# A change to a kernel

A Trainium2 kernel in raw Bass. Each change is traced through the code before it is run; then its result is given, and at the end why.

## The inputs

From the reference program:

~~~python
D_MODEL = 1024
BATCH = 1
SEQ = 1024
DEPTH = 1
HEAD_DIM = 64
POOL_WINDOWS = (2, 4, 8, 16)
POOL_GROUP = 64
POOL_WIDTH = POOL_GROUP * len(POOL_WINDOWS)
ATTN_CONFIGS = ((128, 1), (512, 4), (2048, 16))
HEADS_PER_GROUP = 4
N_ATTN_HEADS = HEADS_PER_GROUP * len(ATTN_CONFIGS)
ATTN_WIDTH = N_ATTN_HEADS * HEAD_DIM
MIX_WIDTH = POOL_WIDTH + ATTN_WIDTH
IN_PROJ_WIDTH = POOL_WIDTH + 3 * ATTN_WIDTH
ATTN_BLOCK = 64
PEER_HEADS = 8
PEER_N_KEYS = 128
PEER_N_EXPERTS = PEER_N_KEYS * PEER_N_KEYS
PEER_HALF = 128
PEER_QUERY_DIM = 2 * PEER_HALF
PEER_TOPK = 16
PEER_CHUNK = 128
RMS_EPS = 1e-6
NEG_INF = -1e30
kernel_name = "hybrid_pool_dilated_alibi_peer_block"
_drawn_inputs = setup_inputs
def setup_inputs(seed: int = 0) -> dict:
    key = jax.random.key(seed)
    ks = jax.random.split(key, 12)
    f32 = jnp.float32
    x = jax.random.normal(ks[0], (BATCH, SEQ, D_MODEL), f32)
    g_mix = 1.0 + 0.02 * jax.random.normal(ks[1], (DEPTH, D_MODEL), f32)
    w_in = jax.random.normal(ks[2], (DEPTH, D_MODEL, IN_PROJ_WIDTH), f32) * D_MODEL ** -0.5
    w_pool = jax.random.normal(ks[3], (DEPTH, len(POOL_WINDOWS), POOL_GROUP, POOL_GROUP), f32) * POOL_GROUP ** -0.5
    pool_scale = 1.0 + 0.02 * jax.random.normal(ks[4], (DEPTH, POOL_WIDTH), f32)
    w_out = jax.random.normal(ks[5], (DEPTH, MIX_WIDTH, D_MODEL), f32) * MIX_WIDTH ** -0.5
    g_ffn = 1.0 + 0.02 * jax.random.normal(ks[6], (DEPTH, D_MODEL), f32)
    w_peer_q = jax.random.normal(ks[7], (DEPTH, D_MODEL, PEER_HEADS * PEER_QUERY_DIM), f32) * D_MODEL ** -0.5
    peer_subkeys = jax.random.normal(ks[8], (DEPTH, PEER_HEADS, 2, PEER_N_KEYS, PEER_HALF), f32) * PEER_HALF ** -0.5
    peer_u = jax.random.normal(ks[9], (DEPTH, PEER_N_EXPERTS, D_MODEL), f32) * D_MODEL ** -0.5
    peer_v = jax.random.normal(ks[10], (DEPTH, PEER_N_EXPERTS, D_MODEL), f32) * PEER_HEADS ** -0.5
    g_final = 1.0 + 0.02 * jax.random.normal(ks[11], (D_MODEL,), f32)
    return {"x": x, "g_mix": g_mix, "w_in": w_in, "w_pool": w_pool, "pool_scale": pool_scale,
            "w_out": w_out, "g_ffn": g_ffn, "w_peer_q": w_peer_q, "peer_subkeys": peer_subkeys,
            "peer_u": peer_u, "peer_v": peer_v, "g_final": g_final}
def setup_inputs(seed=0):
    import zlib
    import numpy as np
    out = dict(_drawn_inputs(seed))
    spreads = {}
    factors = {'g_mix': 3.025, 'pool_scale': 9.841, 'g_final': 7.991, 'g_ffn': 8.0}
    for name, (base, spread) in spreads.items():
        noise = np.random.default_rng([zlib.crc32(name.encode()), seed]).standard_normal(out[name].shape)
        drawn = base * np.exp(spread * noise) if base else spread * noise
        out[name] = __import__('jax').numpy.asarray(drawn.astype(out[name].dtype))
    for name, factor in factors.items():
        out[name] = (out[name] * factor).astype(out[name].dtype)
    return out
~~~

## The kernel

This version passes the check below. Parts that the changes do not touch are left out, as marked.

~~~python
import concourse.bass as bass
from concourse import mybir
from contextlib import ExitStack
F32 = mybir.dt.float32
F32R = mybir.dt.float32r
U32 = mybir.dt.uint32
ALU = mybir.AluOpType
ACT = mybir.ActivationFunctionType
AX = mybir.AxisListType
P = 128
D = 1024
S = 1024
KC = D // P
NT = S // P
HALF = 512
DH = 64
GROUPS = 3
DIL = (1, 4, 16)
NRES = DIL
SPAN = 64
# ... lines 21 to 23 left out
NK = 128
FAR = 3.0e38
IN_PIECES = 2 + 6 * GROUPS
OUT_PIECES = KC
Q_PIECES = 2 * PH
W_OUT0 = IN_PIECES
# ... lines 30 to 34 left out
HT = (4, DT - 4)
# ... lines 36 to 38 left out
GR = 4
# ... lines 40 to 42 left out
A2_BODIES = U_STEPS - STRIPS
B0 = A_BODIES + A2_BODIES
C0 = B0 + STRIPS
V_STEPS1 = BODIES - C0
# ... lines 47 to 52 stand in the diff
        return [(r * SPAN, SPAN) for r in range(NRES[2])]
    length = S // NRES[g]
    out = []
    for r in range(NRES[g]):
        for x in range(length // P + 1):
            lo, hi = max(x * P - SPAN, 0), min(x * P + SPAN, length)
            out.append((r * length + lo, hi - lo))
    return out
def window(g, b):
    if g == 2:
        return b * P, 0, P, [(b, P)]
    per = S // NRES[g] // P
    r, x = b // per, b % per
    lo = SPAN if x == 0 else 0
    hi = 2 * P - SPAN if x == per - 1 else 2 * P
    return b * P - SPAN + lo, lo, hi - lo, [(r * (per + 1) + x, P - lo), (r * (per + 1) + x + 1, hi - P)]
def by_residue(ap, g, r0, nr, l0, nl):
    n = NRES[g]
    return ap.rearrange("p (l r) -> p r l", r=n)[:, r0:r0 + nr, l0:l0 + nl]
def build(nc, x, g_mix, w_in, w_pool, pool_scale, w_out, g_ffn, w_q, subkeys, u, u_rows, v, g_final,
          ident_c, iota_c, bias01_c, bias2_c, sel_c, edge_c, inv_c, out):
    ctx = ExitStack()
    with ctx:
        base = (nc.sbuf_base + 63) // 64 * 64
        def at(name, kb, shape, dt=F32):
            return nc.alloc_sbuf_tensor_at(name, shape, dt, offset=base + int(kb * 1024))
        def sem(name):
            return ctx.enter_context(nc.semaphore(name))
        h_hi = at("h_hi", 0, [P, KC, S], F32R)
        h_lo = at("h_lo", 32, [P, KC, S], F32R)
        xs = at("xs", 64, [P, NT, D])
        ot = at("ot", 64, [P, 2 * GROUPS, S])
        pmix = at("pmix", 88, [P, 2, S])
        w_raw = at("w_raw", 96, [P, 2, 1024])
        w_hi = at("w_hi", 104, [P, 2, 1024], F32R)
        w_lo = at("w_lo", 112, [P, 2, 1024], F32R)
# ... lines 89 to 100 stand in the diff
        inv = at("inv", 127.8125, [P, 2])
        xn = at("xn", 128, [P, 2, D])
        bias01 = at("bias01", 128, [P, 8, 2 * P])
        bias2 = at("bias2", 136, [P, 4, P])
        qt = [at(f"qt{s}", 138 + 28 * s, [P, 2, S]) for s in range(2)]
        kt = [at(f"kt{s}", 146 + 28 * s, [P, 2, S]) for s in range(2)]
        vt = [at(f"vt{s}", 154 + 28 * s, [P, 12, 4 * DH]) for s in range(2)]
        sc = at("sc", 194, [P, 2, 2, 2 * P])
        pr = at("pr", 198, [P, 2, 2, 2 * P])
        pt = at("pt", 202, [P, 2, 4, P])
        PADW = S + 16
# ... lines 112 to 122 stand in the diff
        ix1 = at("ix1", 162, [P, NT, PH, 2, TOP], U32)
        ix1f = at("ix1f", 170, [P, NT, PH, 2, TOP])
        cand = at("cand", 178, [P, PH, TOP * TOP])
        eq = at("eq", 186, [P, PH, TOP, TOP])
# ... lines 127 to 137 left out
        rows = at("rows", 182, [P, GR, D])
# ... lines 139 to 147 left out
        v_hi = at("v_hi", 64, [P, VJ, D], F32R)
        v_lo = at("v_lo", 80, [P, VJ, D], F32R)
        a_hi = at("a_hi", 96, [P, VJ, HALF], F32R)
        a_lo = at("a_lo", 104, [P, VJ, HALF], F32R)
        prod = at("prod", 112, [P, 2, HALF])
        zero = at("zero", 116, [P, HALF], F32R)
        y = at("y", 138, [P, NT, D])
        yo = at("yo", 170, [P, 2, D])
        bank = [ctx.enter_context(nc.psum_tensor(f"bank{k}", [P, HALF], F32)) for k in range(8)]
        act_d = nc.dram_tensor("act_d", [NK, P, DS], F32).ap()
        g_d = nc.dram_tensor("g_d", [STRIPS, P, NK, TW], F32).ap()
# ... lines 159 to 164 stand in the diff
        raw_in = [sem("raw_in0"), sem("raw_in1")]
        hi_done = sem("hi_done")
        lo_done = sem("lo_done")
# ... lines 168 to 174 left out
        pj_done = sem("pj_done")
        pj_free = sem("pj_free")
# ... lines 177 to 179 left out
        pool_ev = sem("pool_ev")
        qk_done = sem("qk_done")
        s_done = sem("s_done")
# ... lines 183 to 185 left out
        pv_done = sem("pv_done")
        ot_ev = sem("ot_ev")
        st_done = sem("st_done")
        st_ev = sem("st_ev")
        al_st = sem("al_st")
        al_e = sem("al_e")
        bc_done = sem("bc_done")
        bc_mul = sem("bc_mul")
        mx_hi = sem("mx_hi")
        mx_lo = sem("mx_lo")
# ... lines 196 to 242 left out
        def bcast_row(row):
            return bass.AP(tensor=row.tensor, offset=row.offset, ap=[[0, P]] + [list(a) for a in row.ap[-1:]])
        PIECE_BANKS = [2, 4]
        for g in range(GROUPS):
            for _ in range(4):
                PIECE_BANKS.append(PIECE_BANKS[-1] + 2)
            PIECE_BANKS += [PIECE_BANKS[-1] + len(v_tiles(g))] * 2
        PJ_G = [PIECE_BANKS[2 + 6 * g + 5] for g in range(GROUPS)]
        PJ_IN = PIECE_BANKS[-1]
# ... lines 252 to 257 stand in the diff
            sp.dma_start(gain[:, :], bcast_row(g_mix)).then_inc(gain_in, 16)
# ... lines 259 to 265 stand in the diff
                        sp.dma_start(dst, src).then_inc(cst_in, 16)
            def load_piece(n, src):
                if n >= 2:
                    sp.wait_ge(lo_done, n - 1)
                sp.dma_start(w_raw[:, n % 2, :], src).then_inc(raw_in[n % 2], 16)
            for n in range(IN_PIECES):
                load_piece(n, win_d[n])
                if n == 2:
                    sp.wait_ge(xt_done, LO_BANKS)
                    sp.dma_start(bias01[:, :, :], bias01_c).then_inc(bias_in, 16)
                    sp.dma_start(bias2[:, :, :], bias2_c).then_inc(bias_in, 16)
# ... lines 277 to 282 stand in the diff
                if i < 2:
                    load_piece(W_Q0 + i, wq_d[i])
            for i in range(NT):
# ... lines 286 to 318 left out
            def loads(hf, it, s):
                sp.dma_start(v_raw[:, s, :, :], v[bass.ds(it * (2 * VJ) + VJ * s, VJ), :, :]
                             .rearrange("j p d -> p j d")).then_inc(v_in[s], 16)
                t0, n = hf * HALF, HT[hf] * P
# ... lines 323 to 348 left out
        def _(pool):
            def lower(n, dst, hi):
                pool.wait_ge(hi_done, n + 1)
                nc.gpsimd.tensor_tensor(dst, w_raw[:, n % 2, :], hi, ALU.subtract).then_inc(lo_done, 1)
# ... lines 353 to 359 stand in the diff
                pool.wait_ge(hi_done, it * 2 + (W_U0 + s + 1))
                nc.gpsimd.tensor_tensor(w_lo[:, s, :], w_raw[:, s, :], w_hi[:, s, :],
                                        ALU.subtract).then_inc(lo_done, 1)
# ... lines 363 to 390 left out
            for hf in range(2):
                with pool.Fori(0, NG2) as it:
                    for s in range(2):
                        for j in range(VJ):
# ... lines 395 to 398 left out
                            nc.gpsimd.tensor_tensor(v_lo[:, j, :], v_raw[:, s, j, :], v_hi[:, j, :],
                                                    ALU.subtract).then_inc(vl_done, 1)
# ... lines 401 to 403 left out
        def _(act):
            def upper(n, dst):
                act.wait_ge(raw_in[n % 2], 16 * (n // 2 + 1))
                nc.scalar.activation(dst, w_raw[:, n % 2, :], ACT.Copy).then_inc(hi_done, 1)
            def upper_slot(n, m):
                if m >= 2:
                    act.wait_ge(pj_done, PIECE_BANKS[m - 2])
                upper(n, w_hi[:, n % 2, :])
            def norm_stats(k, i):
# ... lines 413 to 415 left out
                nc.scalar.activation(xn[:, i % 2, :], xs[:, i, :], ACT.Square,
                                     accum_out=ss[:, k, i:i + 1]).then_inc(ss_done, 1)
                act.wait_ge(rs_done, 2 * n + 1)
                nc.scalar.activation(std[:, k, i:i + 1], rstd[:, k, i:i + 1], ACT.Sqrt).then_inc(std_done, 1)
            def norm_upper(k, i):
                for c in range(2):
                    n = k * LO_BANKS + 2 * i + c
                    act.wait_ge(xt_done, n + 1)
                    nc.scalar.activation(h_hi[:, 4 * c:4 * c + 4, i * P:(i + 1) * P],
                                         bank[(4 if k else 0) + (2 * i + c) % 4][:, :]
                                         .rearrange("p (k t) -> p k t", k=4), ACT.Copy).then_inc(hh_done, 1)
# ... lines 427 to 435 left out
            def take(dst, src_of, scale=1.0):
                n = pj[0]
                act.wait_ge(pj_done, n + 1)
                nc.scalar.activation(dst, src_of(bank[n % 4]), ACT.Copy, scale=scale).then_inc(pj_free, 1)
# ... lines 440 to 445 left out
            def exps(g, k):
                n = g * UNITS + k
                c, b = k // NT, k % NT
                _, lo, w, _ = window(g, b)
                for e in range(2):
                    if e == 0:
                        act.wait_ge(s_done, 2 * n + 2)
# ... lines 453 to 458 left out
            def projections(g):
# ... lines 460 to 462 left out
                if g == 2:
                    act.wait_ge(pv_done, UNITS)
                for q in range(4):
                    n = 2 + 6 * g + q
                    dst = (qt if q < 2 else kt)[g % 2][:, q % 2, :].rearrange("p (r l) -> p r l", r=n_res)
# ... lines 468 to 473 left out
                for j, (_, rows) in enumerate(v_tiles(g)):
                    dst = vt[0][SPAN * (j % 2):SPAN * (j % 2) + rows, j // 2, :] if g == 2 else vt[g][0:rows, j, :]
                    take(dst, lambda b: b[0:rows, 0:4 * DH])
# ... lines 477 to 481 left out
            for _ in projections(0):
                pass
            for g in range(1, GROUPS):
# ... lines 485 to 512 stand in the diff
                act.wait_ge(x1_done, 2 * i + 2)
                norm_stats(1, i)
                if i:
# ... lines 516 to 528 left out
            def chunk(it, s, first, ahead):
# ... lines 530 to 535 left out
                if ahead:
                    act.wait_ge(raw_in[s], it * 16 + 16 * (W_U0 // 2 + 2))
                    nc.scalar.activation(w_hi[:, s, :], w_raw[:, s, :], ACT.Copy).then_inc(hi_done, 1)
# ... lines 539 to 548 left out
            def strip(it, s2, first):
                if not first:
                    act.wait_ge(g_out[s2], it * 16)
                for s in range(2):
                    for q in range(4):
                        n = 4 * s + q
                        act.wait_ge(gp_done, it * 16 + (8 * s2 + n + 1))
                        nc.scalar.activation(g_st[:, s2, :, 4 * n:4 * n + 4],
                                             bank[4 + n % 2][:, :].rearrange("p (t j) -> p j t", t=4),
                                             ACT.Copy).then_inc(gs_done, 1)
# ... lines 559 to 573 left out
            def upper_v(hf, it, s, j, first):
# ... lines 575 to 579 left out
                nc.scalar.activation(v_hi[:, j, :], v_raw[:, s, j, :], ACT.Copy).then_inc(vh_done, 1)
                act.wait_ge(pd_done, it * (2 * VJ) + (n + 1))
                n = HT[hf] * P
                nc.scalar.activation(a_hi[:, j, 0:n], prod[:, j % 2, 0:n], ACT.Copy).then_inc(ah_done, 1)
# ... lines 584 to 591 left out
            for i in range(NT):
# ... lines 593 to 598 left out
                nc.scalar.activation(yo[:, i % 2, :], y[:, i, :] if i < DT else ya[:, :], ACT.Square,
                                     accum_out=ss[:, 2, i:i + 1]).then_inc(ss_done, 1)
                act.wait_ge(rs_done, 2 * (2 * NT + i) + 1)
                nc.scalar.activation(std[:, 2, i:i + 1], rstd[:, 2, i:i + 1], ACT.Sqrt).then_inc(std_done, 1)
        @block.vector
        def _(dve):
            V = nc.vector
            def norm_scale(k, i, src, dst, done):
                n = k * NT + i
                dve.wait_ge(ss_done, n + 1)
                V.tensor_scalar(rstd[:, k, i:i + 1], ss[:, k, i:i + 1], 1.0 / D, EPS, ALU.mult,
                                ALU.add).then_inc(rs_done, 1)
                dve.wait_ge(std_done, n + 1)
                V.reciprocal(rstd[:, k, i:i + 1], std[:, k, i:i + 1]).then_inc(rs_done, 1)
                dve.wait_ge(rs_done, 2 * n + 2)
                V.scalar_tensor_tensor(out=dst, in0=src, scalar=rstd[:, k, i:i + 1], in1=gain[:, :],
                                       op0=ALU.mult, op1=ALU.mult).then_inc(done, 1)
            def norm_lower(k, i):
                for c in range(2):
                    n = k * LO_BANKS + 2 * i + c
                    dve.wait_ge(hh_done, n + 1)
                    cols = slice(i * P, (i + 1) * P)
                    V.tensor_tensor(h_lo[:, 4 * c:4 * c + 4, cols],
                                    bank[(4 if k else 0) + (2 * i + c) % 4][:, :].rearrange("p (k t) -> p k t", k=4),
                                    h_hi[:, 4 * c:4 * c + 4, cols], ALU.subtract).then_inc(hl_done, 1)
            dve.wait_ge(gain_in, 16)
            for i in range(NT):
                norm_scale(0, i, xs[:, i, :], xn[:, i % 2, :], xn_done)
                if i:
# ... lines 628 to 639 stand in the diff
                step(V.tensor_tensor(pb_[:, 0:n1], pp[:, c, 0:n1], pp[:, c, 1:n1 + 1], ALU.add))
                if c == 0:
                    step(V.tensor_tensor(pa[64:128, 0, 0:n2], pb_[64:128, 0:n2], pb_[64:128, 2:n2 + 2], ALU.add))
                    parts = ((0, 64, pb_[0:64, 7:7 + S]), (64, 128, pa[64:128, 0, 6:6 + S]))
                else:
                    step(V.tensor_tensor(pa[:, 1, 0:n2], pb_[:, 0:n2], pb_[:, 2:n2 + 2], ALU.add))
                    step(V.tensor_tensor(pb_[:, 0:n4], pa[:, 1, 0:n4], pa[:, 1, 4:n4 + 4], ALU.add))
                    step(V.tensor_tensor(pa[64:128, 1, 0:n8], pb_[64:128, 0:n8], pb_[64:128, 8:n8 + 8], ALU.add))
                    parts = ((0, 64, pb_[0:64, 4:4 + S]), (64, 128, pa[64:128, 1, 0:S]))
                for a, b, sums in parts:
                    dst = pmix[a:b, c, :]
# ... lines 651 to 654 left out
            for c in range(2):
                for hf in range(2):
                    n = 2 * c + hf
                    dve.wait_ge(pool_mm, n + 1)
                    V.tensor_scalar(pmix[:, c, hf * HALF:(hf + 1) * HALF], bank[6 + n % 2][:, :],
                                    pscale[:, c:c + 1], None, ALU.mult).then_inc(pool_ev, 1)
            def scores(g, k):
                n = g * UNITS + k
                c, b = k // NT, k % NT
                _, lo, w, _ = window(g, b)
                dve.wait_ge(qk_done, n + 1)
                if n >= 2:
# ... lines 667 to 673 stand in the diff
                n = g * UNITS + k
                dve.wait_ge(pt_done, n + 1)
                if n >= 2:
                    dve.wait_ge(pv_done, n - 1)
                tiles = window(g, k % NT)[3]
                for j, (_, rows) in enumerate(tiles):
                    src = bank[6][0:rows, :].rearrange("p (e j q) -> p e j q", e=2, j=2)[:, :, j, :]
                    dst = pt[0:rows, n % 2, :, :].rearrange("p (e j) q -> p e j q", e=2)[:, :, j, :]
                    ins = V.tensor_copy(dst, src)
                ins.then_inc(pt_ev, 1)
            def attn_out(g, k):
                n = g * UNITS + k
                c, b = k // NT, k % NT
                dve.wait_ge(pv_done, n + 1)
                per = S // NRES[g]
                if per >= P:
                    dst = by_residue(ot[:, 2 * g + c, :], g, b * P // per, 1, b * P % per, P)
# ... lines 691 to 745 stand in the diff
                V.tensor_tensor(h_lo[:, 2 + n // 2, cols], ot[:, n // 2, cols], h_hi[:, 2 + n // 2, cols],
                                ALU.subtract).then_inc(mx_lo, 1)
            dve.wait_ge(gain_in, 32)
            for i in range(NT):
                dve.wait_ge(x_in[i], 32)
                for hf in range(2):
                    n = 2 * i + hf
                    dve.wait_ge(op_done, n + 1)
                    cols = slice(hf * HALF, (hf + 1) * HALF)
                    V.tensor_tensor(xs[:, i, cols], bank[n % 4][:, :], xs[:, i, cols], ALU.add).then_inc(x1_done, 1)
# ... lines 756 to 765 left out
            for hp in range(Q_PIECES):
                h, half = hp // 2, hp % 2
                for q in range(2):
                    n = 2 * hp + q
                    dve.wait_ge(sc_done, n + 1)
                    src = [bank[4 + n % 4][:, t * NK:(t + 1) * NK] for t in range(4)]
# ... lines 772 to 780 left out
                    for t in range(4):
                        last = V.max_index(idx[t][:, 8:16], val[t][:, 8:16], rest[t])
                    group([last])
            for t in range(NT):
# ... lines 785 to 793 left out
                V.tensor_tensor(route[:, 2, t, :].rearrange("p (h k) -> p h k", h=PH), top2[:, :, :],
                                top2[:, :, 0:1].broadcast_to([P, PH, TOP]), ALU.subtract).then_inc(g_ask, 1)
# ... lines 796 to 815 left out
            V.tensor_tensor(gate, gate, gsum[:, 1, :, :].unsqueeze(3).broadcast_to([P, NT, PH, TOP]),
                            ALU.mult).then_inc(route_done, 1)
            def dots(it):
                for r in range(GR):
                    dve.wait_ge(row_in[r], it * 16 + 16)
                    V.tensor_tensor_reduce(rows[:, r, :], rows[:, r, :], xn[:, DT % 2, :], 1.0, 0.0, ALU.mult,
                                           ALU.add, uh4[:, r:r + 1]).then_inc(row_used, 1)
# ... lines 823 to 825 left out
            def add_rows(it):
                V.tensor_copy(w4[:, :], uh[:, bass.ds(it * GR, GR)]).then_inc(w4_cp, 1)
                dve.wait_ge(w4_cp, it + 1)
                for r in range(GR):
                    dve.wait_ge(row_in[r], it * 16 + 16 * (U_STEPS + 1))
                    V.scalar_tensor_tensor(out=ya[:, :], in0=rows[:, r, :], scalar=w4[:, r:r + 1], in1=ya[:, :],
                                           op0=ALU.mult, op1=ALU.add).then_inc(row_used, 1)
# ... lines 833 to 835 left out
            for n in range(6):
                w = HT[n % 2] * P
                dve.wait_ge(rt_done, n + 1)
                V.tensor_copy(route_t[:, n // 2, n % 2 * HALF:n % 2 * HALF + w], bank[4 + n % 4][:, 0:w]).then_inc(rt_ev, 1)
# ... lines 840 to 863 left out
            V.tensor_tensor(uh[:, :], uh[:, :], route[:, 2, DT, :], ALU.mult).then_inc(uh_gate, 1)
# ... lines 865 to 870 left out
            def gated(hf, it, s, j, first):
# ... lines 872 to 878 left out
                V.tensor_tensor(prod[:, j % 2, 0:w].rearrange("p (b t) -> p b t", t=TW),
                                a_raw[:, s, j, 0:w].rearrange("p (b t) -> p b t", t=TW),
                                g_raw[:, s, 0:w // TW, j * TW:(j + 1) * TW], ALU.mult).then_inc(pd_done, 1)
            def lower_a(hf, it, n, j):
                w = HT[hf] * P
                dve.wait_ge(ah_done, it * (2 * VJ) + (n + 1))
                V.tensor_tensor(a_lo[:, j, 0:w], prod[:, j % 2, 0:w], a_hi[:, j, 0:w],
                                ALU.subtract).then_inc(al_done, 1)
# ... lines 887 to 893 left out
            def add_residual(hf):
                for n in range(2 * HT[hf]):
                    i, c = 4 * hf + n // 2, n % 2
                    cols = slice(c * HALF, (c + 1) * HALF)
                    V.tensor_tensor(y[:, i, cols], y[:, i, cols], bank[n][:, :], ALU.add).then_inc(y_done, 1)
# ... lines 899 to 913 left out
        def _(pe):
            def both_halves(lhs_hi, lhs_lo, banks, done, n=HALF, between=None):
                for k in range(KC):
# ... lines 917 to 924 left out
                    if between is not None:
                        between(k)
            def norm_turn(k, i):
                n0 = k * NT + i
                pe.wait_ge(xn_done, n0 + 1)
                for c in range(2):
                    n = k * LO_BANKS + 2 * i + c
                    if 2 * i + c >= 4:
                        pe.wait_ge(hl_done, n - 3)
                    for q in range(4):
                        kc = 4 * c + q
# ... lines 936 to 942 stand in the diff
            pj = [0]
            def project(n):
                pe.wait_ge(lo_done, n + 1)
                b = pj[0]
                if b >= 4:
                    pe.wait_ge(pj_free, b - 2)
                both_halves(w_hi[:, n % 2, :], w_lo[:, n % 2, :], [bank[b % 4], bank[(b + 1) % 4]], pj_done)
                pj[0] = b + 2
            def project_v(g, j):
                n = 6 + 6 * g
                first, rows = v_tiles(g)[j]
                per = S // NRES[g]
                b = pj[0]
                pe.wait_ge(lo_done, n + 2)
                pe.wait_ge(pj_free, b - 3)
                for k in range(KC):
                    rhs = [w[:, k // 4, :].rearrange("p (k n) -> p k n", k=4)[:, k % 4, :] for w in (w_hi, w_lo)]
                    lhs = []
                    for h in (h_hi, h_lo):
                        lhs.append(by_residue(h[:, k, :], g, first // per, 1, first % per, rows)[:, 0, :])
                    dst = bank[b % 4][0:rows, 0:4 * DH]
                    pe.matmul(dst, lhs[0], rhs[0], start=(k == 0), stop=False)
                    pe.matmul(dst, lhs[0], rhs[1], start=False, stop=False)
                    ins = pe.matmul(dst, lhs[1], rhs[0], start=False, stop=(k == KC - 1))
                ins.then_inc(pj_done, 1)
                pj[0] = b + 1
            def projection_step(g, k):
                if k < 4:
                    project(2 + 6 * g + k)
                else:
                    for j in range(2 * (k - 4), min(2 * (k - 4) + 2, len(v_tiles(g)))):
                        project_v(g, j)
            def qk(g, k):
# ... lines 976 to 986 stand in the diff
                n = g * UNITS + k
                pe.wait_ge(p_done, n + 1)
                if n:
                    pe.wait_ge(pt_ev, n)
                _, lo, _, tiles = window(g, k % NT)
                for e in range(2):
                    for j, (_, rows) in enumerate(tiles):
                        c0 = lo if j == 0 else P
                        ins = pe.transpose(bank[6][0:rows, (2 * e + j) * P:(2 * e + j + 1) * P],
                                           pr[:, n % 2, e, c0:c0 + rows], ident[:, :])
                ins.then_inc(pt_done, 1)
            def pv(g, k):
                n = g * UNITS + k
                c = k // NT
                pe.wait_ge(pt_ev, n + 1)
                if n:
                    pe.wait_ge(ot_ev, n)
                tiles = window(g, k % NT)[3]
                for e in range(2):
                    for j, (tile, rows) in enumerate(tiles):
                        ins = pe.matmul(bank[7][DH * e:DH * e + DH, 0:P],
                                        vt[g % 2][0:rows, tile, (2 * c + e) * DH:(2 * c + e + 1) * DH],
                                        pt[0:rows, n % 2, 2 * e + j, :], start=(j == 0), stop=(j == len(tiles) - 1))
                ins.then_inc(pv_done, 1)
            project(0)
            project(1)
            for k in range(4 + (len(v_tiles(0)) + 1) // 2):
                projection_step(0, k)
            pool_steps = (8, 18)
            for c in range(2):
                pe.wait_ge(pool_st, pool_steps[c])
                for hf in range(2):
                    if c:
                        pe.wait_ge(pool_ev, hf + 1)
                    for a in (0, DH):
                        ins = pe.matmul(bank[6 + hf][a:a + DH, :], wpool[a:a + DH, c, :],
# ... lines 1023 to 1058 stand in the diff
                if i >= 2:
                    pe.wait_ge(x1_done, 2 * i - 2)
                toks = slice(i * P, (i + 1) * P)
                for k in range(KC):
# ... lines 1063 to 1073 stand in the diff
                if i:
                    norm_turn(1, i - 1)
            norm_turn(1, NT - 1)
            def key_scores(hp):
                pe.wait_ge(pj_free, PJ_IN + 2 * hp + 2)
                for q in range(2):
# ... lines 1080 to 1082 left out
                    for t in range(4):
                        ins = pe.matmul(bank[4 + n % 4][:, t * NK:(t + 1) * NK],
# ... lines 1085 to 1096 left out
            def chunk(it, s, first, between=None):
                pe.wait_ge(lo_done, it * 2 + (W_U0 + s + 1))
                if first:
                    pe.wait_ge(pj_free, PJ_ALL)
# ... lines 1101 to 1163 left out
def kernel(x, g_mix, w_in, w_pool, pool_scale, w_out, g_ffn, w_peer_q, peer_subkeys, peer_u, peer_v, g_final):
# ... lines 1165 to 1170 left out
    def cols(c0):
# ... lines 1172 to 1181 left out
    ins = {
# ... lines 1183 to 1191 left out
        "u": arr(np.asarray(peer_u)[0].reshape(NK, NK, KC, P).transpose(1, 3, 2, 0)).reshape(NK, P, 1024),
        "u_rows": arr(np.asarray(peer_u)[0].reshape(NK, NK, D).transpose(1, 0, 2)).reshape(NK * NK, D),
        "v": arr(np.asarray(peer_v)[0].reshape(NK, NK, D).transpose(1, 0, 2)),
        "g_final": arr(np.asarray(g_final).reshape(1, D)),
    }
    slopes = (2.0 ** (-8.0 * np.arange(1, 13) / 12)).astype(np.float32)
    q = np.arange(P)[:, None]
    rel = np.abs(np.arange(2 * P)[None, :] - SPAN - q)
    bias01 = np.stack([np.where(rel <= SPAN, slopes[h] * (DIL[h // 4] * rel).astype(np.float32), np.float32(1e30))
                       for h in range(8)], axis=1).astype(np.float32)
# ... lines 1202 to 1210 stand in the diff
    for g, w in enumerate((2, 4, 8, 16)):
        rows = slice(DH * (g % 2), DH * (g % 2) + DH)
        n = np.clip(t + w // 2, 0, S) - np.clip(t - w // 2, 0, S)
        edge[rows, g // 2, :] = (1.0 / n).astype(np.float32)
        inv[rows, g // 2] = 1.0 / w
    ins |= {"ident_c": np.eye(P, dtype=np.float32),
            "iota_c": np.ascontiguousarray(np.broadcast_to(np.arange(P, dtype=np.float32), (P, P))),
            "bias01_c": arr(bias01), "bias2_c": arr(bias2), "sel_c": sel, "edge_c": edge, "inv_c": inv}
    nc = bacc.Bacc("TRN2", target_bir_lowering=False, num_devices=1)
    aps = {n: nc.dram_tensor(f"in_{n}", a.shape, mybir.dt.from_np(a.dtype), kind="ExternalInput").ap()
# ... lines 1221 to 1225 left out
~~~

## The check

Each version is built for the chip and then run in the instruction-level simulator with its race detector on. The run must end, and the outputs must be finite and agree with the reference within bounds. A version can fail by a data race, a semaphore race, a deadlock, NaN or inf, wrong values, a read of memory that it has not written, or a refusal by the build. The simulator fills memory that was never written with NaN and refuses most reads of bytes that still belong to an earlier tile.

## Change 1, to the kernel above

~~~diff
--- before.py
+++ after.py
@@ -47,6 +47,8 @@
 NG2 = NK // 8
 assert U_STEPS - V_STEPS1 == NG2
 VJ = 4
+QT = S // 4
+WO_EARLY = 3
 UNITS = 16
 def v_tiles(g):
     if g == 2:
@@ -89,12 +91,11 @@
         gain = at("gain", 120, [P, D])
         ident = at("ident", 124, [P, P])
         iota = at("iota", 124.5, [P, P])
-        stat_nm = at("stat_nm", 125, [P, GROUPS, NT, 4])
-        stat_den = at("stat_den", 125.375, [P, GROUPS, NT, 4])
-        ss = at("ss", 125.75, [P, 3, NT])
-        std = at("std", 125.875, [P, 3, NT])
-        rstd = at("rstd", 126, [P, 3, NT])
-        sel = at("sel", 126.125, [4, 2, P])
+        stats = at("stats", 125, [P, 2, GROUPS, NT * 4 + 28])
+        stat_nm, stat_den = [stats[:, k, :, 0:NT * 4].rearrange("p g (b h) -> p g b h", b=NT) for k in range(2)]
+        ss = at("ss", 126.5, [P, 3, NT])
+        std = at("std", 126.625, [P, 3, NT])
+        rstd = at("rstd", 126.75, [P, 3, NT])
         wpool = at("wpool", 127.125, [P, 2, DH])
         pscale = at("pscale", 127.625, [P, 2])
         edge = at("edge", 127.6875, [P, 2, 16])
@@ -112,11 +113,10 @@
         pp = at("pp", 166, [P, 2, PADW])
         pa = at("pa", 174.125, [P, 2, PADW])
         pb_ = at("pb_", 182.25, [P, PADW])
-        lt = at("lt", 138, [4, 2, GROUPS, S])
-        mn = at("mn", 162, [4, S])
-        den = at("den", 166, [4, S])
-        wo_hi = at("wo_hi", 138, [P, KC, D], F32R)
-        wo_lo = at("wo_lo", 170, [P, KC, D], F32R)
+        lt = at("lt", 104, [P, 2, GROUPS, QT])
+        mn = at("mn", 110, [P, 2, QT])
+        sel = at("sel", 128, [P, 4, 2, P])
+        wo = [at(f"wo{k}", base, [P, 2, D], F32R) for k, base in enumerate((166, 174, 182, 142, 150, 158, 190, 198))]
         sk = at("sk", 138, [P, 2 * PH, NK])
         q2 = at("q2", 146, [P, 2, S])
         top1 = at("top1", 154, [P, NT, PH, 2, TOP])
@@ -159,6 +159,8 @@
         x1_d = nc.dram_tensor("x1_d", [NT, P, D], F32).ap()
         cst_in = sem("cst_in")
         bias_in = sem("bias_in")
+        sel_in = sem("sel_in")
+        stat_pad = sem("stat_pad")
         gain_in = sem("gain_in")
         x_in = [sem(f"x_in{i}") for i in range(NT)]
         sk_in = sem("sk_in")
@@ -252,6 +254,11 @@
         for _ in range(Q_PIECES):
             PIECE_BANKS.append(PIECE_BANKS[-1] + 2)
         PJ_ALL = PIECE_BANKS[-1]
+        AL_LESS, AL_ALL = 4, 12
+        def score_bank(n):
+            return 0 if n >= (GROUPS - 1) * UNITS and n % 2 else 4
+        def stat_place(kind, g):
+            return (2 + kind, g * QT) if g < GROUPS - 1 else (5, kind * QT)
         LO_BANKS = 2 * NT
         @block.sync
         def _(sp):
@@ -259,7 +266,7 @@
             for i in range(NT):
                 sp.dma_start(xs[:, i, :], x_t[i]).then_inc(x_in[i], 16)
                 if i == 1:
-                    consts = ((ident[:, :], ident_c), (iota[:, :], iota_c), (sel[:, :, :], sel_c),
+                    consts = ((ident[:, :], ident_c), (iota[:, :], iota_c),
                               (wpool[:, :, :], w_pool), (pscale[:, :], pool_scale), (edge[:, :, :], edge_c),
                               (inv[:, :], inv_c))
                     for dst, src in consts:
@@ -277,6 +284,9 @@
                     sp.dma_start(gain[:, :], bcast_row(g_ffn)).then_inc(gain_in, 16)
             for n in range(OUT_PIECES):
                 load_piece(W_OUT0 + n, wout_d[n])
+                if n == 1:
+                    sp.wait_ge(s_done, 2 * 2 * UNITS)
+                    sp.dma_start(sel[:, :, :, :], sel_c).then_inc(sel_in, 16)
             sp.wait_ge(mx_lo, 2 * GROUPS * 2 + 4)
             for i in range(NT):
                 sp.dma_start(xs[:, i, :], x_t[i]).then_inc(x_in[i], 16)
@@ -353,7 +363,7 @@
             for n in range(IN_PIECES):
                 lower(n, w_lo[:, n % 2, :], w_hi[:, n % 2, :])
             for n in range(OUT_PIECES):
-                lower(W_OUT0 + n, wo_lo[:, n, :], wo_hi[:, n, :])
+                lower(W_OUT0 + n, wo[n][:, 1, :], wo[n][:, 0, :])
             for n in range(Q_PIECES):
                 lower(W_Q0 + n, w_lo[:, n % 2, :], w_hi[:, n % 2, :])
             def lower_u(it, s):
@@ -485,28 +495,34 @@
                 work = projections(g)
                 for k in range(UNITS):
                     exps(g - 1, k)
-                    for _ in range(2):
+                    for _ in range(2 if k else 0):
                         next(work, None)
                 for _ in work:
                     pass
+            act.wait_ge(pj_done, PJ_IN)
             for k in range(UNITS):
                 exps(GROUPS - 1, k)
+                if k in (2, 3, 5, 6):
+                    n = (2, 3, 5, 6).index(k)
+                    act.wait_ge(pool_ev, 4)
+                    cols = slice(n % 2 * HALF, (n % 2 + 1) * HALF)
+                    nc.scalar.activation(h_hi[:, n // 2, cols], pmix[:, n // 2, cols], ACT.Copy).then_inc(mx_hi, 1)
+                if k in (4, 8, 12):
+                    if k == 4:
+                        act.wait_ge(pv_done, (GROUPS - 1) * UNITS)
+                    upper(W_OUT0 + k // 4 - 1, wo[k // 4 - 1][:, 0, :])
             act.wait_ge(pv_done, GROUPS * UNITS)
-            act.wait_ge(pj_done, PJ_IN)
-            for c in range(2):
-                for hf in range(2):
-                    act.wait_ge(pool_ev, 4)
-                    cols = slice(hf * HALF, (hf + 1) * HALF)
-                    nc.scalar.activation(h_hi[:, c, cols], pmix[:, c, cols], ACT.Copy).then_inc(mx_hi, 1)
-            act.wait_ge(al_st, 3)
+            upper(W_OUT0 + WO_EARLY, wo[WO_EARLY][:, 0, :])
+            upper(W_OUT0 + WO_EARLY + 1, wo[WO_EARLY + 1][:, 0, :])
+            act.wait_ge(al_st, AL_LESS)
             nc.scalar.activation(lt[:, 0, :, :], lt[:, 0, :, :], ACT.Exp).then_inc(al_e, 1)
+            for n in range(WO_EARLY + 2, OUT_PIECES):
+                upper(W_OUT0 + n, wo[n][:, 0, :])
             for n in range(4 * GROUPS):
                 act.wait_ge(bc_mul, n + 1)
                 cols = slice(n % 2 * HALF, (n % 2 + 1) * HALF)
                 nc.scalar.activation(h_hi[:, 2 + n // 2, cols], ot[:, n // 2, cols], ACT.Copy).then_inc(mx_hi, 1)
             act.wait_ge(bc_done, 4 * GROUPS)
-            for n in range(OUT_PIECES):
-                upper(W_OUT0 + n, wo_hi[:, n, :])
             upper_slot(W_Q0, IN_PIECES)
             upper_slot(W_Q0 + 1, IN_PIECES + 1)
             for i in range(NT):
@@ -628,12 +644,13 @@
                     norm_lower(0, i - 1)
             norm_lower(0, NT - 1)
             V.memset(pp[:, :, :], 0.0).then_inc(pool_pad, 1)
+            V.memset(stats[:, :, :, NT * 4:], 1.0).then_inc(stat_pad, 1)
             st = [0]
             def step(ins, sem_=pool_st, count=st):
                 ins.then_inc(sem_, 1)
                 count[0] += 1
                 dve.wait_ge(sem_, count[0])
-            dve.wait_ge(cst_in, 16 * 7)
+            dve.wait_ge(cst_in, 16 * 6)
             for c in range(2):
                 dve.wait_ge(pj_free, 2 * c + 2)
                 n1, n2, n4, n8 = PADW - 1, PADW - 3, PADW - 7, PADW - 15
@@ -667,7 +684,7 @@
                     dve.wait_ge(p_done, n - 1)
                 for e in range(2):
                     table = bias2[:, 2 * c + e, :] if g == 2 else bias01[:, 4 * g + 2 * c + e, lo:lo + w]
-                    V.tensor_tensor_reduce(sc[:, n % 2, e, lo:lo + w], bank[4 + e][:, 0:w],
+                    V.tensor_tensor_reduce(sc[:, n % 2, e, lo:lo + w], bank[score_bank(n) + e][:, 0:w],
                                            table, 1.0, FAR, ALU.add, ALU.min,
                                            stat_nm[:, g, b, 2 * c + e:2 * c + e + 1]).then_inc(s_done, 1)
             def probs_out(g, k):
@@ -691,55 +708,60 @@
                 else:
                     dst = by_residue(ot[:, 2 * g + c, :], g, b * P // per, P // per, 0, per)
                 V.tensor_copy(dst, bank[7][:, 0:P].rearrange("p (r l) -> p r l", l=min(per, P))).then_inc(ot_ev, 1)
-            def stats_out(g):
-                for n in range(4):
-                    m = 4 * g + n
-                    hf = n % 2
-                    dve.wait_ge(st_done, m + 1)
+            def quarter(kind, g):
+                b, c0 = stat_place(kind, g)
+                return bank[b][:, c0:c0 + QT].rearrange("p (r s) -> p s r", r=NRES[g])
+            def natural(ap, g):
+                return ap.rearrange("p (s r) -> p s r", r=NRES[g])
+            dve.wait_ge(bias_in, 32)
+            for n in range(GROUPS * UNITS + 2):
+                if n < GROUPS * UNITS:
+                    scores(n // UNITS, n % UNITS)
+                if 1 <= n <= GROUPS * UNITS:
+                    probs_out((n - 1) // UNITS, (n - 1) % UNITS)
+                if n >= 2:
+                    attn_out((n - 2) // UNITS, (n - 2) % UNITS)
+                m = n - (GROUPS - 1) * UNITS - 6
+                if 0 <= m < 8 and m % 2 == 0:
+                    m //= 2
                     if m == 0:
-                        dve.wait_ge(pv_done, GROUPS * UNITS)
-                    row = lt[0:4, n // 2, g, :]
-                    if g == 0:
-                        dst, src = row[:, hf * HALF:(hf + 1) * HALF], bank[4 + n % 2][0:4, :]
-                    else:
-                        dst = by_residue(row, g, hf * NRES[g] // 2, NRES[g] // 2, 0, S // NRES[g])
-                        src = bank[4 + n % 2][0:4, :].rearrange("p (r l) -> p r l", r=NRES[g] // 2)
-                    V.tensor_copy(dst, src).then_inc(st_ev, 1)
-            dve.wait_ge(bias_in, 32)
+                        dve.wait_ge(pj_done, PJ_IN)
+                    dve.wait_ge(st_done, m // 2 * 2 + 2)
+                    V.tensor_copy(natural(lt[:, m // 2, m % 2, :], m % 2), quarter(m // 2, m % 2)).then_inc(st_ev, 1)
+                if 0 <= m - 8 < 4:
+                    m -= 8
+                    cols = slice(m % 2 * HALF, (m % 2 + 1) * HALF)
+                    dve.wait_ge(mx_hi, m + 1)
+                    V.tensor_tensor(h_lo[:, m // 2, cols], pmix[:, m // 2, cols], h_hi[:, m // 2, cols],
+                                    ALU.subtract).then_inc(mx_lo, 1)
+            al = [0]
+            dve.wait_ge(st_ev, 4)
+            step(V.tensor_tensor(mn[:, 0, :], lt[:, 0, 0, :], lt[:, 0, 1, :], ALU.min), al_st, al)
+            dve.wait_ge(st_done, 6)
+            last = GROUPS - 1
+            step(V.tensor_tensor(natural(mn[:, 0, :], last), natural(mn[:, 0, :], last), quarter(0, last), ALU.min),
+                 al_st, al)
+            low2 = mn[:, 0, :].unsqueeze(1).broadcast_to([P, 2, QT])
+            step(V.tensor_tensor(lt[:, 0, 0:2, :], low2, lt[:, 0, 0:2, :], ALU.subtract), al_st, al)
+            step(V.tensor_tensor(natural(lt[:, 0, last, :], last), natural(mn[:, 0, :], last), quarter(0, last),
+                                 ALU.subtract), al_st, al)
+            assert al[0] == AL_LESS
+            dve.wait_ge(al_e, 1)
+            step(V.tensor_tensor(lt[:, 1, 0:2, :], lt[:, 1, 0:2, :], lt[:, 0, 0:2, :], ALU.mult), al_st, al)
+            step(V.tensor_tensor(natural(lt[:, 1, last, :], last), natural(lt[:, 0, last, :], last),
+                                 quarter(1, last), ALU.mult), al_st, al)
+            step(V.tensor_tensor(mn[:, 1, :], lt[:, 1, 0, :], lt[:, 1, 1, :], ALU.add), al_st, al)
+            step(V.tensor_tensor(mn[:, 1, :], mn[:, 1, :], lt[:, 1, 2, :], ALU.add), al_st, al)
+            step(V.reciprocal(mn[:, 0, :], mn[:, 1, :]), al_st, al)
             for g in range(GROUPS):
-                for k in range(UNITS + 2):
-                    if k < UNITS:
-                        scores(g, k)
-                    if 1 <= k <= UNITS:
-                        probs_out(g, k - 1)
-                    if k >= 2:
-                        attn_out(g, k - 2)
-            for g in range(GROUPS):
-                stats_out(g)
-            al = [0]
-            dve.wait_ge(st_ev, 4 * GROUPS)
-            nm_t, den_t = lt[:, 0, :, :], lt[:, 1, :, :]
-            step(V.tensor_tensor(mn[:, :], nm_t[:, 0, :], nm_t[:, 1, :], ALU.min), al_st, al)
-            step(V.tensor_tensor(mn[:, :], mn[:, :], nm_t[:, 2, :], ALU.min), al_st, al)
-            step(V.tensor_tensor(nm_t, mn[:, :].unsqueeze(1).broadcast_to([4, GROUPS, S]), nm_t, ALU.subtract), al_st, al)
-            dve.wait_ge(al_e, 1)
-            step(V.tensor_tensor(den_t, den_t, nm_t, ALU.mult), al_st, al)
-            step(V.tensor_tensor(den[:, :], den_t[:, 0, :], den_t[:, 1, :], ALU.add), al_st, al)
-            step(V.tensor_tensor(den[:, :], den[:, :], den_t[:, 2, :], ALU.add), al_st, al)
-            step(V.reciprocal(mn[:, :], den[:, :]), al_st, al)
-            step(V.tensor_tensor(nm_t, nm_t, mn[:, :].unsqueeze(1).broadcast_to([4, GROUPS, S]), ALU.mult), al_st, al)
+                step(V.tensor_tensor(lt[:, 0, g, :], lt[:, 0, g, :], mn[:, 0, :], ALU.mult), al_st, al)
+            assert al[0] == AL_ALL
             dve.wait_ge(ot_ev, GROUPS * UNITS)
             for n in range(4 * GROUPS):
                 cols = slice(n % 2 * HALF, (n % 2 + 1) * HALF)
                 dve.wait_ge(bc_done, n + 1)
                 V.tensor_tensor(ot[:, n // 2, cols], ot[:, n // 2, cols], bank[n % 4][:, :],
                                 ALU.mult).then_inc(bc_mul, 1)
-            for c in range(2):
-                for hf in range(2):
-                    cols = slice(hf * HALF, (hf + 1) * HALF)
-                    dve.wait_ge(mx_hi, 2 * c + hf + 1)
-                    V.tensor_tensor(h_lo[:, c, cols], pmix[:, c, cols], h_hi[:, c, cols],
-                                    ALU.subtract).then_inc(mx_lo, 1)
             for n in range(4 * GROUPS):
                 cols = slice(n % 2 * HALF, (n % 2 + 1) * HALF)
                 dve.wait_ge(mx_hi, 4 + n + 1)
@@ -936,7 +958,7 @@
                         ins = pe.transpose(bank[(4 if k else 0) + (2 * i + c) % 4][:, q * P:(q + 1) * P],
                                            xn[:, i % 2, kc * P:(kc + 1) * P], ident[:, :])
                     ins.then_inc(xt_done, 1)
-            pe.wait_ge(cst_in, 16 * 7)
+            pe.wait_ge(cst_in, 16 * 6)
             for i in range(NT):
                 norm_turn(0, i)
             pe.wait_ge(hl_done, LO_BANKS)
@@ -976,11 +998,13 @@
                 n = g * UNITS + k
                 c, b = k // NT, k % NT
                 k0, _, w, _ = window(g, b)
-                if n:
+                if n and score_bank(n) == score_bank(n - 1):
                     pe.wait_ge(s_done, 2 * n)
+                elif n:
+                    pe.wait_ge(s_done, 2 * n - 2)
                 for e in range(2):
                     rows = slice(DH * e, DH * e + DH)
-                    ins = pe.matmul(bank[4 + e][:, 0:w], qt[g % 2][rows, c, b * P:(b + 1) * P],
+                    ins = pe.matmul(bank[score_bank(n) + e][:, 0:w], qt[g % 2][rows, c, b * P:(b + 1) * P],
                                     kt[g % 2][rows, c, k0:k0 + w], start=True, stop=True)
                 ins.then_inc(qk_done, 1)
             def turn(g, k):
@@ -1023,36 +1047,56 @@
                                         pa[a:a + DH, c, 8 + hf * HALF:8 + (hf + 1) * HALF], start=True, stop=True)
                     ins.then_inc(pool_mm, 1)
             pe.wait_ge(pool_ev, 4)
-            for g in range(GROUPS):
-                pe.wait_ge(pj_free, PJ_G[g])
-                qk(g, 0)
-                for k in range(UNITS):
-                    turn(g, k)
-                    if k + 1 < UNITS:
-                        qk(g, k + 1)
-                    if k:
-                        pv(g, k - 1)
-                    if g + 1 < GROUPS and k < 4 + (len(v_tiles(g + 1)) + 1) // 2:
-                        projection_step(g + 1, k)
-                pv(g, UNITS - 1)
-            for m in range(4 * GROUPS):
-                g, n = m // 4, m % 4
-                if m == 0:
+            def turn_stats(kind, g):
+                per, steps = S // NRES[g], S // NRES[g] // 4
+                runs = min(P, steps)
+                nq = max(min(P, per) // runs, 1)
+                b_, c0 = stat_place(kind, g)
+                pick = ident[:, :].rearrange("p (r q l) -> p q r l", q=nq, l=runs)
+                for b in range(NT):
+                    t0 = b * P % per
+                    for q in range(nq):
+                        Q = t0 // steps + q
+                        c = c0 + b * P // per * steps + t0 % steps
+                        ins = pe.matmul(bank[b_][32 * Q:32 * Q + 32, c:c + P // nq],
+                                        stats[:, kind, g, 4 * b:4 * b + 32], pick[:, q],
+                                        start=True, stop=True)
+                ins.then_inc(st_done, 1)
+            pe.wait_ge(pj_free, PJ_G[0])
+            qk(0, 0)
+            asked = 1
+            for n in range(GROUPS * UNITS):
+                g, k = n // UNITS, n % UNITS
+                turn(g, k)
+                while asked < min(n + (3 if n + 1 >= (GROUPS - 1) * UNITS else 2), GROUPS * UNITS):
+                    if asked % UNITS == 0:
+                        pe.wait_ge(pj_free, PJ_G[asked // UNITS])
+                    qk(asked // UNITS, asked % UNITS)
+                    asked += 1
+                if n:
+                    pv((n - 1) // UNITS, (n - 1) % UNITS)
+                if g + 1 < GROUPS and k < 4 + (len(v_tiles(g + 1)) + 1) // 2:
+                    projection_step(g + 1, k)
+                m = n - (GROUPS - 1) * UNITS - 2
+                if 0 <= m < 8 and m % 2 == 0:
+                    if m == 0:
+                        pe.wait_ge(stat_pad, 1)
+                    turn_stats(m // 4, m // 2 % 2)
+            pv(GROUPS - 1, UNITS - 1)
+            for kind in range(2):
+                if kind == 0:
                     pe.wait_ge(s_done, 2 * GROUPS * UNITS)
-                if m >= 2:
-                    pe.wait_ge(st_ev, m - 1)
-                stat = (stat_nm, stat_den)[n // 2]
-                for q in range(4):
-                    ins = pe.transpose(bank[4 + n % 2][0:4, q * P:(q + 1) * P], stat[:, g, 4 * (n % 2) + q, :],
-                                       ident[:, :])
-                ins.then_inc(st_done, 1)
-            pe.wait_ge(al_st, 8)
+                turn_stats(kind, GROUPS - 1)
+            pe.wait_ge(sel_in, 16)
             for n in range(4 * GROUPS):
+                g, c = n // 4, n // 2 % 2
+                pe.wait_ge(al_st, AL_ALL - GROUPS + 1 + g)
                 if n >= 4:
                     pe.wait_ge(bc_mul, n - 3)
-                g, c = n // 4, n // 2 % 2
-                pe.matmul(bank[n % 4][:, :], sel[0:4, c, :], lt[0:4, 0, g, n % 2 * HALF:(n % 2 + 1) * HALF],
-                          start=True, stop=True).then_inc(bc_done, 1)
+                for q in range(2):
+                    ins = pe.matmul(bank[n % 4][:, q * QT:(q + 1) * QT], sel[:, 2 * (n % 2) + q, c, :],
+                                    lt[:, 0, g, :], start=True, stop=True)
+                ins.then_inc(bc_done, 1)
             for i in range(NT):
                 if i == 0:
                     pe.wait_ge(bc_mul, 4 * GROUPS)
@@ -1063,11 +1107,11 @@
                     if i == 0:
                         pe.wait_ge(mx_lo, 2 * k + 2)
                         pe.wait_ge(lo_done, W_OUT0 + k + 1)
-                    for lhs, rhs in ((h_hi, wo_hi), (h_hi, wo_lo), (h_lo, wo_hi)):
+                    for lhs, rhs in ((h_hi, 0), (h_hi, 1), (h_lo, 0)):
                         for h in range(2):
                             ins = pe.matmul(bank[(2 * i + h) % 4][:, :], lhs[:, k, toks],
-                                            rhs[:, k, h * HALF:(h + 1) * HALF], start=(k == 0 and rhs is wo_hi
-                                                                                      and lhs is h_hi),
+                                            wo[k][:, rhs, h * HALF:(h + 1) * HALF],
+                                            start=(k == 0 and rhs == 0 and lhs is h_hi),
                                             stop=(k == KC - 1 and lhs is h_lo))
                             if k == KC - 1 and lhs is h_lo:
                                 ins.then_inc(op_done, 1)
@@ -1202,9 +1246,10 @@
     k = np.arange(P)[None, :]
     bias2 = np.stack([np.where(q // 64 == k // 64, slopes[8 + h] * (DIL[2] * np.abs(q - k)).astype(np.float32),
                                np.float32(1e30)) for h in range(4)], axis=1).astype(np.float32)
-    sel = np.zeros((4, 2, P), np.float32)
+    sel = np.zeros((P, 4, 2, P), np.float32)
     for h in range(4):
-        sel[h, h // 2, DH * (h % 2):DH * (h % 2) + DH] = 1.0
+        for quarter in range(4):
+            sel[32 * quarter + h, quarter, h // 2, DH * (h % 2):DH * (h % 2) + DH] = 1.0
     edge = np.zeros((P, 2, 16), np.float32)
     inv = np.zeros((P, 2), np.float32)
     t = np.concatenate([np.arange(8), np.arange(S - 8, S)])
~~~

### Trace

1. Hunks in order.
- Constants `QT`=256 and `WO_EARLY`=3.
- `stats` replaces the two stat buffers, `ss/std/rstd` move, `sel` leaves 126.125.
- `lt` moves to 104, `mn` to 110, `sel` to 128, and `wo[0..7]` replace `wo_hi/wo_lo`.
- Semaphores `sel_in` and `stat_pad` are new, with helpers `score_bank` and `stat_place`.
- SP drops `sel` from the constants and loads it after out piece 1.
- Pool lowers into `wo`.
- ACT skips work at k=0 and does the pmix casts and three out pieces inside group 2.
- DVE adds a pad memset, new score banks, one flat loop, and the merge on 128 partitions.
- PE gets a flat loop, `turn_stats`, a two-matmul broadcast, and the new `wo` operand.
- Host: `sel` becomes [128,4,2,128].

2. Small buffers. `stats` is 2·3·60·4 = 1440 B, from 125 to 126.41. `ss` starts at 126.5, `std` at 126.625, and `rstd` ends at 126.84, before `wpool` at 127.125. The visible names are disjoint; the left-out allocations cannot be checked.

3. `lt` takes 2·3·256·4 = 6 KiB (104-110) and `mn` 2 KiB (110-112), both inside `w_hi`. Is `w_hi` still being read? DVE's first `lt` copy follows `dve.wait_ge(pj_done, PJ_IN)`, so every input projection has read it, and Pool's reads preceded those through `lo_done`. The next writer is `upper_slot(W_Q0, ...)`, behind `act.wait_ge(bc_done, 4 * GROUPS)`, after all broadcasts read `lt`. `mn` is last read before `al_st` 12, hence before `bc_done` 12.

4. `sel` is 4 KiB at 128-132, over `bias01`. SP waits `s_done` 2·2·16 = 64, so every unit of groups 0 and 1 has been scored. Group 2 uses `bias2` at 136. PE waits `sel_in` 16. The later `xn` writes follow `x1_done`, after the broadcasts. The constant list now holds six DMAs and both printed waits say `16 * 6`.

5. `wo` slots of 8 KiB. Slots 0-2 (166-190) cover `qt1`, `kt1` and the front of `vt1`. ACT writes them from k=4 on, after `pv_done` 32: group 1 has finished, and group 2 uses side 0. Slots 3-5 (142-166), 6 (190-198) and 7 (198-206) cover side 0, `vt1`'s tail, `sc`, `pr` and `pt`; they come after `pv_done` 48. Pool writes each low half after `hi_done`, which ACT raised after those waits. Pool's low half of slot 6 is `sc`; ACT's reads of it were earlier on the same FIFO. The comprehension's own `base` does not alter the `base` that `at` closes over.

6. Raw pieces. Out pieces 20 and 21 load once `lo_done` reaches 19 and 20. SP then waits `s_done` 64, and piece 22 waits `lo_done` 21, supplied by Pool after ACT's cast at k=4. Piece 22 is wanted at k=12. ACT's order is 20, 21, 22 in the loop, then 23, 24, Exp, 25, 26, 27, so it is monotone for `lower`. None of it needs the merge before Exp, so there is no cycle.

7. ACT skipping work at k=0. Can PE block? PE n=0 asks `qk(1)` before `projection_step(1,0)`, so ACT reaches `exps(0,1)` and then starts the work. In group 1, `projections(2)` waits `pv_done` 16. `pv(15)` now sits at PE n=16, after `turn(16)` (needs `p_done` 17, which ACT gives first) and before `projection_step(2,0)`. DVE's `probs_out(15)` comes at n=16 after `scores(16)`, and `qk(16)` was issued at PE n=15 once `pj_free` reached `PJ_G[1]`, which the takes in ACT's `work` supply. The generator's yields are partly left out; two steps per unit from k=1 still cover two takes per preceding PE step.

8. Score banks. n=32 uses bank 4 like n=31 and waits `s_done` 64. n=33 uses bank 0 and waits 64, with banks 0-3 evacuated because `qk(32)` waited `PJ_G[2]`. n=34 returns to bank 4 and waits 66, meaning unit 32 was scored. n=47 waits 92, unit 45 scored. Each bank is free when rewritten.

9. PE and DVE around the stats. PE calls `turn_stats` at n=34, 36, 38, 40, into bank 2 (kind 0), then bank 3 (kind 1). DVE copies at n=38, 40, 42, 44, waiting `st_done` 2, 2, 4, 4. Both halves of a bank are therefore written before DVE reads it, so no bank collision. PE n=40 needs `pt_ev` 40, given at DVE n=40, before the wait at 42. Bank 5 is written after `s_done` 96 and read after `st_done` 6. After halving, m is at most 3, so the `m - 8` branch stays quiet until n=46..49, which covers its four values.

10. Geometry. Group 0: steps 256, nq=1; block 3 goes to Q=1, column 128. Group 1: per 256, steps 64, nq=2; block 3 has t0=128, Q=2,3, c=256+64. Group 2: per 64, steps 16, nq=4; block 7 lands at c0+224, width 32, two residues by 16. All 256 columns of all four quadrants are covered. `quarter` reads (r s) as s,r, and `natural` writes (s r), so token = s·n + r. Values match.

11. Rows 4-31 of each quadrant: lhsT columns `4*b:4*b+32` reach at most 60, inside the group. They hold later blocks' stats or the pad 1.0, behind `stat_pad`. Are they finite after the merge? The minimum over groups makes every exponent at most 0 and one of them 0, and the denominators are positive, so the reciprocal is finite. `sel` zeros remove them. Group 1's `stat_den` is complete at n=38 through `p_done`.

12. Merge counts: min, min, subtract, subtract = 4 = `AL_LESS`; mult, mult, add, add, reciprocal = 9; three more = 12. PE waits 10+g. Each tensor_tensor has one PSUM input, as the Trainium skill's PSUM page demands. Every dependent op follows a `step` wait.

13. Written bits: several `start=True` matmuls share a bank at disjoint columns. Per the Trainium skill's PSUM page, `first_mm` clears bits and not data, and nothing here accumulates. Outputs at partitions 0/32/64/96 with 32 columns are legal tiles. `pick[:, q]` is [128, r, l] against a 2-D output of equal count (2·16=32). Whether the builder compares shapes or counts is not printed; the Trainium skill does not say.

14. Moved pmix casts: they write `h_hi[:, 0:2]` after ACT's `pj_done` `PJ_IN`, so projections no longer read it. DVE's `h_lo` follows `mx_hi`. The `mx_lo` total is 4+12, equal to SP's wait of 16. The out-projection waits `lo_done` per `wo[k]`, and `start` is true only at k=0 for the high/high pair.

15. Weighing. No fault was found. The riskiest new access is `lt` over `w_hi`, closed by `dve.wait_ge(pj_done, PJ_IN)` and `act.wait_ge(bc_done, 4 * GROUPS)`. The remaining doubts are the 3-D moving operand and names left out. The forecast is a pass.

Verdict before the run: it passes the check (chance of passing: 82 in 100).

### Result

The version passed the check.

## Why change 1 passed

A near version failed with a data race:

~~~text
PsumBankConflict: PSUM bank conflict (core 0): PE WRITE(bank2) and the earlier DVE READ(bank2) both use PSUM bank 2, partitions 0-31, and nothing orders them: the earlier instruction is DVE instruction #320 and engine PE is only synchronized with DVE instructions through #319.
Prior Instruction I-2748 : DVE TensorCopy wait:S[st_done]>=1 out=[dt.float32@lt_83_set:[[1536, 128], [1, 256]]] in=[dt.float32@bank2_set:[[512, 128], [1, 256]]]  update:S[st_ev]++1
[cut]
~~~

From that version to this one:

~~~diff
--- before.py
+++ after.py
@@ -92,10 +92,9 @@
         ident = at("ident", 124, [P, P])
         iota = at("iota", 124.5, [P, P])
-        stats = at("stats", 125, [P, 2, P])
-        stat_nm, stat_den = [stats[:, k, 0:GROUPS * NT * 4].rearrange("p (g b h) -> p g b h", g=GROUPS, b=NT)
-                             for k in range(2)]
-        ss = at("ss", 126, [P, 3, NT])
-        std = at("std", 126.125, [P, 3, NT])
-        rstd = at("rstd", 126.25, [P, 3, NT])
+        stats = at("stats", 125, [P, 2, GROUPS, NT * 4 + 28])
+        stat_nm, stat_den = [stats[:, k, :, 0:NT * 4].rearrange("p g (b h) -> p g b h", b=NT) for k in range(2)]
+        ss = at("ss", 126.5, [P, 3, NT])
+        std = at("std", 126.625, [P, 3, NT])
+        rstd = at("rstd", 126.75, [P, 3, NT])
         wpool = at("wpool", 127.125, [P, 2, DH])
         pscale = at("pscale", 127.625, [P, 2])
@@ -646,5 +645,5 @@
             norm_lower(0, NT - 1)
             V.memset(pp[:, :, :], 0.0).then_inc(pool_pad, 1)
-            V.memset(stats[:, :, GROUPS * NT * 4:P], 1.0).then_inc(stat_pad, 1)
+            V.memset(stats[:, :, :, NT * 4:], 1.0).then_inc(stat_pad, 1)
             st = [0]
             def step(ins, sem_=pool_st, count=st):
@@ -723,10 +722,10 @@
                 if n >= 2:
                     attn_out((n - 2) // UNITS, (n - 2) % UNITS)
-                m = n - (GROUPS - 1) * UNITS - 4
+                m = n - (GROUPS - 1) * UNITS - 6
                 if 0 <= m < 8 and m % 2 == 0:
                     m //= 2
                     if m == 0:
                         dve.wait_ge(pj_done, PJ_IN)
-                    dve.wait_ge(st_done, m + 1)
+                    dve.wait_ge(st_done, m // 2 * 2 + 2)
                     V.tensor_copy(natural(lt[:, m // 2, m % 2, :], m % 2), quarter(m // 2, m % 2)).then_inc(st_ev, 1)
                 if 0 <= m - 8 < 4:
@@ -1061,5 +1060,5 @@
                         c = c0 + b * P // per * steps + t0 % steps
                         ins = pe.matmul(bank[b_][32 * Q:32 * Q + 32, c:c + P // nq],
-                                        stats[:, kind, 4 * (g * NT + b):4 * (g * NT + b) + 32], pick[:, q],
+                                        stats[:, kind, g, 4 * b:4 * b + 32], pick[:, q],
                                         start=True, stop=True)
                 ins.then_inc(st_done, 1)
~~~

The easiest place to break was bank 2. `stat_place` puts group 0's `stat_nm` values (minima) in columns 0-255 and group 1's in 256-511, and PE fills them in two `turn_stats` calls, at n=34 and n=36. `dve.wait_ge(st_done, m // 2 * 2 + 2)` makes DVE wait for 2, 2, 4, 4, so both halves are written before either is read. Bank 3 is treated alike.

In the near version the wait was `m + 1`, with copies starting at n=36. The message shows that copy: `S[st_done]>=1`, 256 columns of bank 2 into `lt`. The conflicting PE write is likely group 1's at n=36. There `pv` of unit 35 waits `ot_ev` 35, given by DVE's `attn_out` of unit 34 just before the copy. That fits PE being synchronized only through #319, while the copy is #320.

The deciding rule is in the message and the PSUM skill page: two engines on one bank and quadrant must be ordered, even for disjoint columns. The page measures such TensorE/VectorE overlap as `PSUM_COLLISION` on trn2, with wrong reads. A chip run of this kernel was not run. Two of the changed lines order the copy. The wait does so directly. The move from n=36 to n=38 does so indirectly: `probs_out` of unit 37 then comes first and waits `pt_done` 38, which PE raises in `turn` of unit 37, after its `turn_stats` at n=36.

The trace in hindsight. The forecast was right. Step 9 decided it: PE calls at n=34, 36, 38, 40 against DVE waits 2, 2, 4, 4, recounted and true. Step 12's "Each tensor_tensor has one PSUM input" is false: the first `min` takes two `lt` operands and no PSUM; the true bound is at most one. Step 15 named `lt` over `w_hi` as the riskiest access, though bank 2 is where the near version failed. The pass settles, for this builder and simulator, step 13's doubt about the three-dimensional `pick` operand. Steps 2 and 7 leaned partly on left-out allocations and yields.

To carry over. When PE fills one PSUM bank and quadrant in several separately signalled steps, check that the first wait of the engine reading it counts the last write there, not just the write to its own columns, or that PE waits for the read before its next write there.
